# A change to a kernel

A Trainium2 kernel in raw Bass. Each change is traced through the code before it is run; then its result is given, and at the end why.

## The inputs

From the reference program:

~~~python
D_MODEL = 1024
BATCH = 1
SEQ = 256
DEPTH = 2
GDN_HEADS = 4
GDN_DK = 128
GDN_DV = 128
CONV_WIDTH = 4
GDN_CHUNK = 64
ATT_HEADS = 4
ATT_DH = 128
IDX_HEADS = 4
IDX_DH = 64
TOPK_MAX = 256
Q_BLOCK = 128
GLA_HEADS = 4
GLA_DK = D_MODEL // 2 // GLA_HEADS
GLA_DV = D_MODEL // GLA_HEADS
GLA_RANK = 16
GLA_TAU = 16.0
GLA_CHUNK = 64
N_GROUPS = 4
EXPERTS_PER_GROUP = 8
N_EXPERTS = N_GROUPS * EXPERTS_PER_GROUP
TOP_K_EXPERTS = 2
D_EXPERT = 512
MOE_BLOCK = 128
ROPE_THETA = 10000.0
EPS = 1e-6
GDN_QK = GDN_HEADS * GDN_DK
GDN_V = GDN_HEADS * GDN_DV
ATT_W = ATT_HEADS * ATT_DH
EVEN_SPLITS = [GDN_QK, GDN_QK, GDN_V, GDN_V, GDN_HEADS, GDN_HEADS,
               ATT_W, ATT_W, ATT_W, IDX_HEADS * IDX_DH, IDX_DH, IDX_HEADS]
EVEN_IN = int(sum(EVEN_SPLITS))
EVEN_MIX = GDN_V + ATT_W
ODD_SPLITS = [GLA_HEADS * GLA_DK, GLA_HEADS * GLA_DK, GLA_HEADS * GLA_DV,
              GLA_HEADS * GLA_DV, GLA_RANK]
ODD_IN = int(sum(ODD_SPLITS))
ODD_MIX = GLA_HEADS * GLA_DV
def setup_inputs(seed=0):
    out = dict(first_inputs(seed))
    for name, value in second_inputs(seed + 1).items():
        if name != "x":
            out[name + "_2"] = value
    return out
def setup_inputs(seed=0):
    import zlib
    import numpy as np
    out = dict(_drawn_inputs(seed))
    spreads = {}
    factors = {'norm_mix': 2.814,
     'gdn_dt_bias': 8.0,
     'gdn_out_norm': 6.363,
     'gla_b_gate2': 3.718,
     'gla_out_norm': 8.0,
     'router_group_b': 8.0,
     'router_exp_b': 5.638,
     'b_gate_2': 8.0,
     'b_forget_2': 64.0,
     'mla_q_norm_2': 8.0,
     'mla_kv_norm_2': 8.0,
     'conv_b_2': 5.904,
     'conv_ln_g_2': 7.117,
     'conv_ln_b_2': 8.0,
     'b_router_group_2': 8.0,
     'b_router_expert_2': 7.271}
    for name, (base, spread) in spreads.items():
        noise = np.random.default_rng([zlib.crc32(name.encode()), seed]).standard_normal(out[name].shape)
        drawn = base * np.exp(spread * noise) if base else spread * noise
        out[name] = jnp.asarray(drawn.astype(out[name].dtype))
    for name, factor in factors.items():
        out[name] = (out[name] * factor).astype(out[name].dtype)
    return out
~~~

## The kernel

This version passes the check below. Parts that the changes do not touch are left out, as marked.

~~~python
from contextlib import ExitStack
import concourse.bass as bass
import concourse.mybir as mybir
import numpy as np
ALU = mybir.AluOpType
ACT = mybir.ActivationFunctionType
F32 = mybir.dt.float32
I32 = mybir.dt.int32
U32 = mybir.dt.uint32
AX = mybir.AxisListType
P = 128
D = 1024
KD = D // P
S = 256
NT = S // P
H = 4
CH = 64
NCH = S // CH
E = 32
NG, EG = 4, 8
CAP = 64
WIN = 32
TRI = (E - 2) // 3
# ... lines 24 to 26 left out
SLOT = 4096
NP, PART = 8, 3072
# ... lines 29 to 37 left out
EARLY = ("ones", "small", "ident", "inv", "c", "norm_mix0", "ada_b0")
# ... lines 39 to 45 left out
    def rotation(half, heads, width, first=0):
# ... lines 47 to 59 left out
    half = np.zeros((P, 2, CH))
# ... lines 61 to 98 left out
def parameter_columns(a):
    c = {"c": cols(a["c"][0]), "final": cols(a["final_norm"])}
    for l in range(2):
# ... lines 102 to 104 left out
        c[f"rw{l}"] = router_columns(a["router_group_w"][l], a["router_exp_w"][l].transpose(1, 0, 2).reshape(D, E))
# ... lines 106 to 134 left out
    def due(self, name, n=1):
        if self.loops:
            assert name in self.loops[-1][0] or n == 0, f"{name} in a loop"
        self.skip(name, n)
        return self.value(name)
# ... lines 140 to 157 left out
logits_ready max_ready exp_ready probs_ready turned turned_read attn_ready attn_read
norms_read gates_ready gate_pre cums_ready decay_pre decay_ready qk_ready qkn_ready
mats_ready scales_ready tri_ready tri_read kv_ready kv_read
state_ready wstate_ready vnew_ready dstate_ready scan_out
mix_ready heads_squared heads_scaled heads_spread
# ... lines 163 to 169 stand in the diff
stored
""".split()
def build(nc, a, vec_at, vec_w, dense_at, out):
    ctx = ExitStack()
    with ctx:
        slab_words = NR * SLOT + vec_w + 2 * KD * S + 2 * S + 18517
        slab = ctx.enter_context(nc.sbuf_tensor("slab", [P, slab_words], F32))
        psum = ctx.enter_context(nc.psum_tensor("psum", [P, 8, 512], F32))
        sems = {n: ctx.enter_context(nc.semaphore(n)) for n in SIGNALS}
        for m in range(4):
            for n in ("step", "column", "row", "loaded", "up", "silu", "hid", "used"):
# ... lines 181 to 183 left out
        for s in (3, 7):
            sems[f"part{s}"] = ctx.enter_context(nc.semaphore(f"part{s}"))
        def view(at, *dims):
            n = int(np.prod(dims))
            assert 0 <= at and at + n <= slab_words, (at, dims, slab_words)
            v = slab[:, at:at + n]
            if len(dims) == 2:
                v = v.rearrange("p (a b) -> p a b", a=dims[0])
            if len(dims) == 3:
                v = v.rearrange("p (a b c) -> p a b c", a=dims[0], b=dims[1])
            return v
        ring = view(0, NR, SLOT)
        parts = view(0, NP, PART)
# ... lines 197 to 200 left out
        HO = XO + KD * S
        hT = view(HO, KD, S)
        cosM, sinM = view(HO + KD * S, S), view(HO + KD * S + S, S)
        AO = HO + KD * S + 2 * S
# ... lines 205 to 228 left out
        def sl(s, k, at=0, n=None):
            w = SLOT // k
            return ring[:, s, :].rearrange("p (k n) -> p k n", k=k)[:, :, at:at + (n or w)]
        def narrow(s, n):
            return ring[:, s, 0:KD * n].rearrange("p (k n) -> p k n", k=KD)
        def blocks(words):
            return words.rearrange("p (j g n) -> p j g n", j=2, g=3)
# ... lines 236 to 242 stand in the diff
            return [(wd[at + j], widths[j]) for j in range(first, len(widths) if last is None else last)]
        ada1 = dense_fills("ada0")[:ADA_FIRST]
        even_fills = dense_fills("even_in") + dense_fills("ada0", ADA_FIRST) + dense_fills("ada1") + dense_fills("even_out")
        gla_fills = dense_fills("gla_in") + dense_fills("gla_out")
# ... lines 247 to 253 left out
        PAIR_FREE = {1: [1, 2, 3, 4, 5, 6], 2: [1, 2, 4]}
# ... lines 255 to 260 left out
        def _(sp):
            early = max(sum(vec_at[n]) for n in EARLY)
            sp.dma_start(vec[:, 0:early], a["vec"][:, 0:early]).then_inc(sems["inputs_in"], 16)
            sp.dma_start(xT.rearrange("p k n -> p (k n)"), a["xT"]).then_inc(sems["inputs_in"], 16)
            at = [FIRST_SLOT, 0, 0]
            free = [0] * (NR * SLOT // 1024)
            def wait_free(first, size, until):
                own = range(first // 1024, (first + size) // 1024)
                need = max(free[u] for u in own)
                if need > at[2]:
                    sp.wait_ge(sems["unit_done"], need)
                    at[2] = need
                for u in own:
                    free[u] = until
                at[0] = (first + size) % (NR * SLOT)
            def fill(f, until):
                first = after(at[0], SLOT)
                wait_free(first, SLOT, until)
                src, n = f
                sp.dma_start(ring[:, first // SLOT, 0:n], src[:, 0:n]).then_inc(sems[f"slot{first // SLOT}"], 16)
            def phase(fills, free, units):
                for f, u in zip(fills, free):
                    fill(f, at[1] + u)
# ... lines 284 to 301 stand in the diff
                    phase(ada1, ADA_FREE, ADA_FIRST)
                    phase(even_fills[0:1], EVEN_FREE[0:1], 0)
                    sp.dma_start(vec[:, early:], a["vec"][:, early:]).then_inc(sems["constants_in"], 16)
                    phase(even_fills[1:], EVEN_FREE[1:], EVEN_UNITS)
# ... lines 306 to 312 left out
            for n in range(2):
                sp.wait_ge(sems["norm_ready"], (norms - 1) * KD + half * (n + 1))
                sp.dma_start(out[:, half * S * n:half * S * n + half * S],
                             xT[:, half * n:half * n + half, :].rearrange("p k n -> p (k n)")).then_inc(sems["stored"], 16)
            sp.wait_ge(sems["stored"], 32)
        PER = AO
# ... lines 319 to 325 left out
        A0 = PER + 288 + 2 * S
        assert A0 == AO + 800
        def slot(q):
            first = after(q.at, SLOT)
# ... lines 330 to 333 left out
        def part(q):
            first = after(q.at, PART)
            s = first // PART
            q.at = (first + PART) % (NP * PART)
            q.e.wait_ge(sems[PART_IN[s]], q.due(PART_IN[s], 16))
            return blocks(parts[:, s, :])
        def accumulate(out_ap, pairs):
            for n, (lhs, rhs) in enumerate(pairs):
# ... lines 342 to 357 left out
        def pe_features(u, s, src, c0, first=None, width=512):
# ... lines 359 to 378 left out
        def act_squares(q, dst, wait=True):
            for b in range(KD // 2):
# ... lines 381 to 383 left out
                A.activation(dst[:, c, :], xT[:, c, :], ACT.Square, scale=D ** -0.5).then_inc(sems["sq_ready"], 1)
# ... lines 385 to 483 left out
        def dve_router_weights(q, m, at):
            w, tmp, sums = v(ROUTER[m], KD, NG + E), view(at, KD, NG + E), view(at + 288, 2, NG + E)
            gain, shift = gains(m)
            V.tensor_tensor(tmp, w, along(shift, NG + E), ALU.mult)
            V.tensor_tensor(w, w, along(gain, NG + E), ALU.mult).then_inc(sems["dve_step"], 1)
            q.e.wait_ge(sems["dve_step"], q.due("dve_step"))
            V.tensor_reduce(sums[:, 0, :], tmp.rearrange("p k n -> p n k"), AX.X, ALU.add)
            V.tensor_reduce(sums[:, 1, :], w.rearrange("p k n -> p n k"), AX.X, ALU.add).then_inc(sems["weights_pre"], 1)
# ... lines 492 to 549 left out
        def act_token_scales(q, m, turn_banks, rbank):
# ... lines 551 to 554 left out
            A.activation(raw[0:64 + NG + E, :], psum[0:64 + NG + E, rbank, 0:S], ACT.Copy).then_inc(sems["router_read"], 1)
# ... lines 556 to 565 left out
        def pe_out(q, m, src, early, late, out_banks, turn_banks, weights_at, scales=None):
            w = [slot(q), slot(q)]
            for part in (early, late):
                if part is late:
                    q.e.wait_ge(sems["mix_ready"], q.due("mix_ready"))
                for n, b in enumerate(out_banks):
                    if part is early and n == 2 and m == 1:
                        q.e.wait_ge(sems["fill_read"], q.due("fill_read", 2))
                    for j in range(2):
                        c0 = P * (2 * (n % 2) + j)
                        for k in part:
                            ins = mm(psum[:, b, S * j:S * j + S], sl(w[n // 2], KD)[:, k, c0:c0 + P], src[:, k, :],
                                     start=(part is early and j == 0 and k == early[0]),
                                     stop=(part is late and j == 1 and k == late[-1]), skip_group_check=True)
                    if part is early and scales is not None:
                        if n == 0:
                            pe_head_sums(q, osq, 1)
                        if n == 1:
                            pe_head_rows(q, scales)
                    if part is late:
                        ins.then_inc(sems["unit_done"], 1)
                        if n == 0:
                            pe_router_weights(q, weights_at, turn_banks[2])
                        else:
                            pe_turn_tokens(q, m, n - 1, turn_banks, out_banks[0])
            pe_turn_tokens(q, m, 3, turn_banks, out_banks[0])
# ... lines 592 to 611 left out
        class Attention:
# ... lines 613 to 623 left out
            def dve_max(self, q, t, bias, op=ALU.add):
                q.e.wait_ge(sems["logits_ready"], q.due("logits_ready"))
                lg = self.lg[:, t]
# ... lines 627 to 629 left out
                V.tensor_reduce(self.nmax[:, t, :], lg, AX.X, ALU.max, negate=True).then_inc(sems["max_ready"], 1)
# ... lines 631 to 1229 left out
        def dve_delta_out(q):
# ... lines 1231 to 1236 left out
            V.tensor_tensor(mix[:, 0:H, :], mix[:, 0:H, :], banks(2, 2, H, S), ALU.mult).then_inc(sems["mix_ready"], 1)
# ... lines 1238 to 1272 left out
        gmix = view(A0 + 6144, KD, S)
# ... lines 1274 to 1321 left out
                q.e.wait_ge(sems["fill_read"], q.due("fill_read"))
# ... lines 1323 to 1328 left out
            A.activation(gr[:, 2 * c:2 * c + 2, :], banks(c % 2, 1, 2, S), ACT.Silu).then_inc(sems["fill_read"], 1)
# ... lines 1330 to 1461 left out
        def dve_gla_out(q):
            q.e.wait_ge(sems["heads_squared"], q.due("heads_squared"))
            m = gmix.rearrange("p (h i) s -> p h i s", i=2)
# ... lines 1465 to 1467 left out
            for h in (0, 2):
                q.e.wait_ge(sems["fill_read"], q.due("fill_read", 2))
# ... lines 1470 to 1480 left out
                ins.then_inc(sems["mix_ready"], 1)
        GLA_OUT, GLA_TURN = (4, 5, 0, 1), (2, 3, 6, 7)
        def pe_gla(q):
            pe_gla_in(q)
            pe_gla_att(q)
# ... lines 1486 to 1492 stand in the diff
            act_gla_out(q)
            q.skip("unit_done", 4)
        def dve_gla(q):
            q.skip("unit_done", 13)
            dve_gla_gates(q)
            dve_gla_qk(q)
            q.skip("lin_read", 4)
            dve_gla_att(q)
# ... lines 1501 to 1546 stand in the diff
               skip_group_check=True)
            mm(psum[:, rbank, 160:224], ones, over(chosen[:, 0, :], NT), start=False, stop=False, skip_group_check=True)
            mm(psum[:, rbank, 192:224], ones, chosen[:, 1, :], start=False, stop=True, skip_group_check=True)\
                .then_inc(sems["ranks_ready"], 1)
        def dve_route(q, m, rbank):
            V.memset(lg[:, :, NG + E:], OFF)
            q.e.wait_ge(sems["router_turned"], q.due("router_turned"))
            for t in range(NT):
                ins = V.scalar_tensor_tensor(out=lg[:, t, 0:NG + E], in0=psum[:, rbank, S + 40 * t:S + 40 * t + NG + E],
# ... lines 1556 to 1558 left out
            for t in range(NT):
                ins = V.max(top[:, t, 0, :], lg[:, t, E:])
            ins.then_inc(sems["dve_step"], 1)
            q.e.wait_ge(sems["dve_step"], q.due("dve_step"))
            for t in range(NT):
                ins = V.max_index(idx[:, t, 0, :], top[:, t, 0, :], lg[:, t, E:])
            ins.then_inc(sems["dve_step"], 1)
            q.e.wait_ge(sems["dve_step"], q.due("dve_step"))
            for t in range(NT):
                ins = V.tensor_scalar(pen[:, t, :], v("iota")[:, 0:NG], idx[:, t, 0, 0:1], OFF, ALU.not_equal, ALU.mult)
            ins.then_inc(sems["dve_step"], 1)
            q.e.wait_ge(sems["dve_step"], q.due("dve_step"))
            V.tensor_tensor(el.rearrange("p t (g e) -> p t g e", g=NG), lg[:, :, 0:E].rearrange("p t (g e) -> p t g e", g=NG),
                            along(pen, EG), ALU.add).then_inc(sems["dve_step"], 1)
            q.e.wait_ge(sems["dve_step"], q.due("dve_step"))
            for t in range(NT):
                ins = V.max(top[:, t, 1, :], el[:, t, :])
            ins.then_inc(sems["dve_step"], 1)
            q.e.wait_ge(sems["dve_step"], q.due("dve_step"))
            for t in range(NT):
                ins = V.max_index(idx[:, t, 1, :], top[:, t, 1, :], el[:, t, :])
            ins.then_inc(sems["dve_step"], 1)
            q.e.wait_ge(sems["dve_step"], q.due("dve_step"))
            for t in range(NT):
                ins = V.tensor_scalar(chosen[:, t, :], v("iota"), idx[:, t, 1, 0:1], None, ALU.is_equal)
            ins.then_inc(sems["dve_step"], 1)
            q.e.wait_ge(sems["dve_step"], q.due("dve_step"))
            for t in range(NT):
                ins = V.scalar_tensor_tensor(out=chosen[:, t, :], in0=v("iota"), scalar=idx[:, t, 1, 1:2], in1=chosen[:, t, :],
# ... lines 1588 to 1590 left out
            V.tensor_scalar(ntop, top[:, :, :, 0], -1.0, None, ALU.mult).then_inc(sems["route_pre"], 1)
            q.e.wait_ge(sems["ranks_ready"], q.due("ranks_ready"))
            V.tensor_tensor(rank, psum[:, rbank, 128:192].rearrange("p (t e) -> p t e", t=NT), chosen, ALU.mult)
            V.tensor_copy(counts, psum[:, rbank, 192:224]).then_inc(sems["dve_step"], 1)
            q.e.wait_ge(sems["dve_step"], q.due("dve_step"))
            V.tensor_tensor(gated, v("slots").unsqueeze(1).unsqueeze(1).broadcast_to([P, NT, 2, CAP]),
                            along(rank[:, :, 0:2], CAP), ALU.is_equal).then_inc(sems["place_ready"], 1)
        def triples_of(x):
            return x.rearrange("p (i g) -> p i g", g=3)
        def dve_windows(q, m):
            third, c3 = over(v("iota")[:, 0:3], TRI), counts[:, 2:]
            V.memset(sel[:, 0:2], 1.0)
            V.scalar_tensor_tensor(out=triples_of(key[:, 2:]), in0=triples_of(c3), scalar=4.0, in1=third, op0=ALU.mult, op1=ALU.subtract).then_inc(sems["dve_step"], 1)
            q.e.wait_ge(sems["dve_step"], q.due("dve_step"))
            V.tensor_reduce(fullest, triples_of(key[:, 2:]), AX.X, ALU.max).then_inc(sems["dve_step"], 1)
            q.e.wait_ge(sems["dve_step"], q.due("dve_step"))
            V.tensor_tensor(triples_of(sel[:, 2:]), triples_of(key[:, 2:]), along(fullest, 3), ALU.is_equal).then_inc(sems["dve_step"], 1)
            q.e.wait_ge(sems["dve_step"], q.due("dve_step"))
            V.tensor_tensor(triples_of(spot[:, 0, 2:]), triples_of(sel[:, 2:]), third, ALU.mult)
            V.scalar_tensor_tensor(out=spot[:, 1, :], in0=sel, scalar=-float(WIN), in1=counts, op0=ALU.mult, op1=ALU.add).then_inc(sems["dve_step"], 1)
            q.e.wait_ge(sems["dve_step"], q.due("dve_step"))
            V.tensor_reduce(extra_of, triples_of(spot[:, 0, 2:]), AX.X, ALU.add)
            V.tensor_reduce(most, spot[:, 1, :], AX.X, ALU.max).then_inc(sems["dve_step"], 1)
            q.e.wait_ge(sems["dve_step"], q.due("dve_step"))
            V.tensor_copy(extras, extra_of)
            V.tensor_copy(flags[:, m:m + 1], most).then_inc(sems["windows_ready"], 1)
# ... lines 1617 to 1621 left out
            V.tensor_reduce(r4[:, :, :, 0], spot[:, :, 2:].rearrange("p t (i g) -> p t i g", g=3), AX.X, ALU.max).then_inc(sems["dve_step"], 1)
            q.e.wait_ge(sems["dve_step"], q.due("dve_step"))
        def dve_window_gates(q):
            g4 = gate4.rearrange("p t (i g) -> p t i g", g=4)
            V.tensor_copy(g4[:, :, :, 1:], gates[:, :, 2:].rearrange("p t (i g) -> p t i g", g=3))
            V.tensor_tensor(spot[:, :, 2:], gates[:, :, 2:], over(sel[:, 2:], NT), ALU.mult).then_inc(sems["dve_step"], 1)
            q.e.wait_ge(sems["dve_step"], q.due("dve_step"))
            V.tensor_reduce(g4[:, :, :, 0], spot[:, :, 2:].rearrange("p t (i g) -> p t i g", g=3), AX.X, ALU.add).then_inc(sems["dve_step"], 1)
            q.e.wait_ge(sems["dve_step"], q.due("dve_step"))
        def dve_route2(q, m):
# ... lines 1632 to 1635 left out
            V.tensor_tensor(gates, chosen, ex, ALU.mult).then_inc(sems["dve_step"], 1)
            q.e.wait_ge(sems["dve_step"], q.due("dve_step"))
            V.tensor_reduce(den, gates, AX.X, ALU.add).then_inc(sems["dve_step"], 1)
            q.e.wait_ge(sems["dve_step"], q.due("dve_step"))
            V.tensor_tensor(den, den, gsum, ALU.mult).then_inc(sems["dve_step"], 1)
            q.e.wait_ge(sems["dve_step"], q.due("dve_step"))
            V.reciprocal(den, den).then_inc(sems["dve_step"], 1)
            q.e.wait_ge(sems["dve_step"], q.due("dve_step"))
            V.tensor_tensor(gates, gates, along(den, E), ALU.mult).then_inc(sems["dve_step"], 1)
            q.e.wait_ge(sems["dve_step"], q.due("dve_step"))
            dve_window_gates(q)
            V.tensor_tensor(gated, gated, along(gates[:, :, 0:2], CAP), ALU.mult).then_inc(sems["gated_ready"], 1)
# ... lines 1648 to 1650 left out
        def dve_place(q, i):
            V.tensor_tensor(place.rearrange("p t (g n) -> p t g n", g=4), v("slots")[:, 0:WIN].unsqueeze(1).unsqueeze(1).broadcast_to([P, NT, 4, WIN]),
                            along(windows_of(rank4, i), WIN), ALU.is_equal).then_inc(sems["place_ready"], 1)
        def dve_gated(q, i):
            V.tensor_tensor(gated.rearrange("p t a b -> p t (a b)").rearrange("p t (g n) -> p t g n", g=4),
                            place.rearrange("p t (g n) -> p t g n", g=4), along(windows_of(gate4, i), WIN), ALU.mult)\
                .then_inc(sems["gated_ready"], 1)
            q.e.wait_ge(sems["gated_ready"], q.due("gated_ready"))
# ... lines 1659 to 1665 left out
        def pe_gather(q, spots):
            q.e.wait_ge(sems["place_ready"], q.due("place_ready"))
            for k in range(KD):
                ins = accumulate(banks(2, 2, KD, P)[:, k, :], [(xN[:, t, P * k:P * k + P], spots[:, t, :]) for t in range(NT)])
                if k % 4 == 3:
                    ins.then_inc(sems["gathered"], 1)
        def pe_scatter(q, first, last, begin=False):
            for c in range(first, last):
                ins = mm(y[:, c, :], ysl[:, P * c:P * c + P], gatedT, start=begin and c % 2 == 0, stop=False, skip_group_check=True)
            return ins
        def pe_pair(q, kind):
            if kind == 1:
                for n in range(2):
                    for half in range(2):
                        w = slot(q)
                        if n == 0 and half == 1:
                            q.e.wait_ge(sems["xg_ready"], q.due("xg_ready"))
                        for i in range(KD // 2):
                            k = half * (KD // 2) + i
                            for e in range(2):
                                ins = mm(psum[CAP * e:CAP * e + CAP, n, :], xg[:, k, CAP * e:CAP * e + CAP],
# ... lines 1687 to 1689 left out
            else:
                for half in range(2):
                    w = slot(q)
                    if half == 1:
                        q.e.wait_ge(sems["xg_ready"], q.due("xg_ready"))
                    for i in range(KD // 2):
                        k = half * (KD // 2) + i
                        for e in range(2):
                            ins = mm(psum[CAP * e:CAP * e + CAP, 0, :], xg[:, k, CAP * e:CAP * e + CAP], sl(w, KD)[:, e * (KD // 2) + i, :],
                                     start=(k == 0), stop=(k == KD - 1), skip_group_check=True)
                    ins.then_inc(sems["unit_done"], 1)
            pe_gather(q, place)
            fc = 4 if kind == 1 else 2
            pe_turn_hidden(q, fc)
            q.e.wait_ge(sems["hidT_ready"], q.due("hidT_ready"))
            q.e.wait_ge(sems["xg_half"], q.due("xg_half"))
            w = slot(q)
            for half in range(2):
                if half == 1:
                    pe_turn_gates(q)
                    q.e.wait_ge(sems["xg_ready"], q.due("xg_ready"))
                    if kind == 1:
                        w = slot(q)
                for f in range(fc):
                    for e in range(2):
# ... lines 1715 to 1718 left out
                        ins = mm(psum[CAP * e:CAP * e + CAP, 2 + half, :], hidT[:, f, CAP * e:CAP * e + CAP], rhs,
                                 start=(f == 0), stop=(f == fc - 1), skip_group_check=True)
                ins.then_inc(sems["unit_done"], 1)
        def pe_turn_hidden(q, fc):
            q.e.wait_ge(sems["hid_ready"], q.due("hid_ready"))
            for f in range(fc):
                ins = nc.tensor.transpose(psum[:, 0, P * f:P * f + P], hid[:, P * f:P * f + P], ident)
            ins.then_inc(sems["hid_turned"], 1)
        def pe_turn_gates(q):
            q.e.wait_ge(sems["gated_ready"], q.due("gated_ready"))
            for t in range(NT):
                ins = nc.tensor.transpose(psum[:, 1, P * t:P * t + P], gated[:, t].rearrange("p a b -> p (a b)"), ident)
# ... lines 1731 to 1741 stand in the diff
                        k = 2 * s + j
                        for g in (1, 2, 3, 0):
                            ins = mm(psum[WIN * g:WIN * g + WIN, n, :], xg[:, k, WIN * g:WIN * g + WIN], weights_of(w, j, g, extra),
                                     start=(k == 0), stop=(k == KD - 1), skip_group_check=True)
                    ins.then_inc(sems["unit_done"], 1)
            q.e.wait_ge(sems["half_ready"], q.due("half_ready"))
            q.e.wait_ge(sems["results_ready"], q.due("results_ready"))
            if not last:
                pe_gather(q, place)
            if kind == 2:
                q.e.wait_ge(sems["gatedT_ready"], q.due("gatedT_ready"))
            pe_scatter(q, 0, KD // 2, begin)
            fc = 4 if kind == 1 else 2
            pe_turn_hidden(q, fc)
            pe_scatter(q, KD // 2, KD, begin)
            q.e.wait_ge(sems["hidT_ready"], q.due("hidT_ready"))
            if not last:
                q.e.wait_ge(sems["xg_half"], q.due("xg_half"))
            pe_triple_down(q, fc, 0, extra)
            pe_turn_gates(q)
            if last and kind == 1:
# ... lines 1763 to 1776 stand in the diff
                        ins = mm(psum[WIN * g:WIN * g + WIN, 2 + half, :], hidT[:, f, WIN * g:WIN * g + WIN], weights_of(w, j, g, extra),
                                 start=(f == 0), stop=(f == fc - 1), skip_group_check=True)
                ins.then_inc(sems["unit_done"], 1)
        def act_gathered(q, m):
            gain, shift = gains(m)
            q.e.wait_ge(sems["gathered"], q.due("gathered"))
            q.skip("gathered")
            for k in range(KD // 2):
                ins = A.activation(xg[:, k, :], banks(2, 1, 4, P)[:, k, :], ACT.Identity, scale=gain[:, k:k + 1], bias=shift[:, k:k + 1])
            ins.then_inc(sems["xg_half"], 1)
        def dve_gathered(q, m):
            gain, shift = gains(m)
            q.e.wait_ge(sems["gathered"], q.due("gathered", 2))
            for k in range(KD // 2, KD):
                ins = V.tensor_scalar(xg[:, k, :], banks(3, 1, 4, P)[:, k - 4, :], gain[:, k:k + 1], shift[:, k:k + 1], ALU.mult, ALU.add)
            ins.then_inc(sems["xg_ready"], 1)
        def act_pass(q, m, kind, pair=False, last=False):
# ... lines 1794 to 1797 left out
            A.activation(sil[:, 0:f], psum[:, 0, 0:f], ACT.Silu).then_inc(sems["silu_ready"], 1)
            if not last:
                act_gathered(q, m)
            q.e.wait_ge(sems["hid_turned"], q.due("hid_turned"))
            A.activation(hidT[:, 0:f // P, :], banks(0, 1, f // P, P), ACT.Copy).then_inc(sems["hidT_ready"], 1)
            q.e.wait_ge(sems["unit_done"], q.due("unit_done", down))
            A.activation(ysl[:, 0:512], psum[:, 2, :], ACT.Copy).then_inc(sems["half_ready"], 1)
            q.skip("unit_done", 1 if pair or kind == 2 else 2)
        def dve_hidden(q, kind, units):
            f = 512 if kind == 1 else 256
            q.e.wait_ge(sems["unit_done"], q.due("unit_done", units))
            q.e.wait_ge(sems["silu_ready"], q.due("silu_ready"))
            up = psum[:, 1, :] if kind == 1 else psum[:, 0, f:2 * f]
            V.tensor_tensor(hid[:, 0:f], up, sil[:, 0:f], ALU.mult).then_inc(sems["hid_ready"], 1)
        def dve_gates_turned(q):
            q.e.wait_ge(sems["gated_turned"], q.due("gated_turned"))
            V.tensor_copy(gatedT, psum[:, 1, 0:S]).then_inc(sems["gatedT_ready"], 1)
# ... lines 1815 to 1819 left out
        def dve_triple(q, m, kind, i, last=False):
# ... lines 1821 to 1829 left out
        def dve_results(q, units):
            q.e.wait_ge(sems["unit_done"], q.due("unit_done", units))
            V.tensor_copy(ysl[:, 512:], psum[:, 3, :]).then_inc(sems["results_ready"], 1)
        BODY = {1: 2, 2: 4}
        def pe_experts(q, m, src, kind):
            n = BODY[kind]
            passes = (TRI - 2) // n
            per = {n: 48 for n in PART_IN}
            per.update(gatedT_ready=n, half_ready=n, results_ready=n, hid_ready=n, hidT_ready=n, xg_half=n, xg_ready=n, gated_ready=n, place_ready=n)
            pe_pair(q, kind)
            q.e.wait_ge(sems["windows_ready"], q.due("windows_ready"))
# ... lines 1841 to 1859 left out
        def pe_finish(q, m, kind, extra):
            q.e.wait_ge(sems["half_ready"], q.due("half_ready"))
            q.e.wait_ge(sems["gatedT_ready"], q.due("gatedT_ready"))
            pe_scatter(q, 0, 2).then_inc(sems["sum_done"], 1)
            pe_scatter(q, 2, 4).then_inc(sems["sum_done"], 1)
            if kind == 1:
# ... lines 1866 to 1868 left out
                q.e.wait_ge(sems["results_ready"], q.due("results_ready"))
                pe_scatter(q, 4, 6).then_inc(sems["sum_done"], 1)
                pe_scatter(q, 6, 8).then_inc(sems["sum_done"], 1)
            else:
                pe_sum_turn(q, 0)
                q.e.wait_ge(sems["results_ready"], q.due("results_ready"))
                pe_scatter(q, 4, 6).then_inc(sems["sum_done"], 1)
                pe_sum_turn(q, 1)
                pe_scatter(q, 6, 8).then_inc(sems["sum_done"], 1)
# ... lines 1878 to 1893 left out
        def dve_sum(q, m, b):
            q.e.wait_ge(sems["sum_done"], q.due("sum_done"))
# ... lines 1896 to 1942 left out
        def act_experts(q, m, kind):
# ... lines 1944 to 1954 left out
            q.e.wait_ge(sems["windows_ready"], q.due("windows_ready"))
            act_over(q.e, m, 4 if kind == 1 else 2)
            act_pass(q, m, kind, last=True)
        def dve_experts(q, m, kind):
# ... lines 1959 to 1976 left out
            q.e.wait_ge(sems["windows_ready"], q.due("windows_ready"))
# ... lines 1978 to 1981 left out
        def pe_over(pe, m, src, fc, gates_turned, first_read, results_read):
            ahead = 1 if m < 2 else 0
            landed = 160
            with pe.If(pe.value_load(flags[0:1, m:m + 1]) > WIN):
                pe.wait_ge(sems["gatedT_ready"], gates_turned)
                pe.wait_ge(sems["half_ready"], first_read)
                pe.wait_ge(sems["results_ready"], results_read)
# ... lines 1989 to 1994 left out
                with pe.Fori(0, E) as e:
# ... lines 1996 to 1999 left out
                    for f in range(fc):
                        pe.wait_ge(over_sem(m, "loaded"), e * (landed * fc) + landed * (f + 1))
# ... lines 2002 to 2005 left out
                        pe.wait_ge(over_sem(m, "hid"), e * fc + (f + 1))
# ... lines 2007 to 2009 left out
        def act_over(act, m, fc):
            with act.If(act.value_load(flags[0:1, m:m + 1]) > WIN):
                with act.Fori(0, E * fc) as n:
                    act.wait_ge(over_sem(m, "up"), n + 1)
                    A.activation(over_sil, psum[:, 0, 0:S], ACT.Silu).then_inc(over_sem(m, "silu"), 1)
        def dve_over(dve, m, fc):
            base, ahead = (KD, 1) if m < 2 else (0, 0)
            with dve.If(dve.value_load(flags[0:1, m:m + 1]) > WIN):
# ... lines 2018 to 2032 left out
                with dve.Fori(0, E) as e:
# ... lines 2034 to 2036 left out
                    V.tensor_copy(over_gate, psum[:, 1, 0:S]).then_inc(over_sem(m, "step"), 1)
                    dve.wait_ge(over_sem(m, "step"), e * (1 + fc) + (base + 3))
                    for f in range(fc):
                        dve.wait_ge(over_sem(m, "silu"), e * fc + (f + 1))
                        V.tensor_tensor(over_sil, over_sil, over_gate, ALU.mult).then_inc(over_sem(m, "step"), 1)
                        dve.wait_ge(over_sem(m, "step"), e * (1 + fc) + (base + 4 + f))
                        V.tensor_tensor(over_hid, psum[:, 0, S:2 * S], over_sil, ALU.mult).then_inc(over_sem(m, "hid"), 1)
                dve.wait_ge(over_sem(m, "used"), E * fc + 1)
        def pool_over(pool, m, fc):
            kind, l = (1, m) if fc == 4 else (2, m - 2)
            pair, triples = a[f"pairs{kind}"][l], a[f"triples{kind}"][l]
            def bring(dst, src):
                pool.dma_start(dst, src).then_inc(over_sem(m, "loaded"), 16)
            pool.wait_ge(sems["windows_ready"], m + 1)
            with pool.If(pool.value_load(flags[0:1, m:m + 1]) > WIN):
                for e in range(2):
                    for f in range(fc):
                        pool.wait_ge(over_sem(m, "used"), e * fc + (f + 1))
# ... lines 2055 to 2067 left out
                with pool.Fori(0, TRI) as i:
                    for g in range(3):
                        for f in range(fc):
                            pool.wait_ge(over_sem(m, "used"), i * (3 * fc) + ((2 + g) * fc + f + 1))
# ... lines 2072 to 2081 left out
        def pe_moe(q, m, src, kind, rbank):
# ... lines 2083 to 2095 left out
            q.e.wait_ge(sems["xg_half"], q.due("xg_half"))
# ... lines 2097 to 2138 left out
        merged = view(MA0 + 2048, KD, S)
# ... lines 2140 to 2249 left out
                q.e.wait_ge(sems["fill_read"], q.due("fill_read", n))
# ... lines 2251 to 2259 left out
            ins.then_inc(sems["fill_read"], 1)
# ... lines 2261 to 2444 left out
        def dve_fox(q):
            q.e.wait_ge(sems["fox_row"], q.due("fox_row", 2))
            for t in range(NT):
                q.e.wait_ge(sems["logits_ready"], q.due("logits_ready"))
                x = fox.lg[:, t]
# ... lines 2450 to 2455 left out
        MIX2_OUT, MIX2_TURN = (0, 1, 2, 3), (4, 5, 6, 7)
        def pe_merge(q, l):
# ... lines 2458 to 2460 left out
            for half in range(2):
# ... lines 2462 to 2468 left out
                for j in range(4):
# ... lines 2470 to 2474 left out
                    for n in range(4):
                        ins = accumulate(banks(4 + 2 * (j % 2), 2, 4, S)[:, n, :],
                                         [(sl(br[n // 2], 4)[:, 2 * (n % 2) + k, P * dc:P * dc + P], ys[:, 2 * n + k, :])
                                          for k in range(2)])
# ... lines 2479 to 2485 stand in the diff
            q.e.wait_ge(sems["fill_read"], q.due("fill_read", sum(len(f) for f in FILL.values())))
            for j in range(4):
                A.activation(gts[:, j], gts[:, j], ACT.Sigmoid).then_inc(sems["gts_ready"], 1)
            q.skip("unit_done", 4)
# ... lines 2490 to 2501 left out
        def dve_merge(q, l):
            q.skip("lin_read", 9)
            q.skip("unit_done", 16)
            for half in range(2):
                if half == 1:
                    q.skip("unit_done", 8)
                for j in range(4):
# ... lines 2509 to 2514 left out
                    ins = V.tensor_reduce(merged[:, dc, :], pr.rearrange("p n s -> p s n"), AX.X, ALU.add)
                    ins.then_inc(sems["gts_read" if dc < KD - 1 else "mix_ready"], 1)
            dve_router_weights2(q, 2 + l, MIX2_TURN[2])
            dve_residual(q, 2 + l, MIX2_OUT, MIX2_TURN)
# ... lines 2519 to 2542 left out
        def dve_mix2(q, l):
            q.skip("unit_done", 16)
            dve_conv2(q, l)
            dve_mla_norm(q, l)
            dve_forget(q, l)
            dve_rotate(q)
            dve_mla(q)
# ... lines 2550 to 2556 stand in the diff
            q = Engine(pe)
            q.at = FIRST_SLOT
            q.ada = q.ada_read = 0
            q.ada_bank = None
            q.e.wait_ge(sems["inputs_in"], q.due("inputs_in", 64))
            for l in range(2):
# ... lines 2563 to 2570 left out
                pe_moe(q, l, hT, 1, (EVEN_OUT, GLA_OUT)[l][0])
            for l in range(2):
                pe_mix2(q, l)
                pe_moe(q, 2 + l, xT, 2, MIX2_OUT[0])
        @block.scalar
        def _(act):
            q = Engine(act)
            q.ada, q.ada_bank = 0, None
            for j, n in enumerate(("positions", "positions_2")):
# ... lines 2580 to 2586 left out
            for l in range(2):
# ... lines 2588 to 2593 left out
                act_moe(q, l, 1, (EVEN_TURN, GLA_TURN)[l], (EVEN_OUT, GLA_OUT)[l][0])
            for l in range(2):
                act_mix2(q, l)
                act_moe(q, 2 + l, 2, MIX2_TURN, MIX2_OUT[0])
                act_affine(q, xT, w2("ln2_g_2", l), w2("ln2_b_2", l))
        @block.vector
        def _(dve):
# ... lines 2601 to 2605 left out
            for l in range(2):
# ... lines 2607 to 2617 left out
                dve_moe(q, l, 1, (EVEN_OUT, GLA_OUT)[l][0])
# ... lines 2619 to 2637 left out
def dense_blocks(a):
    even, gla = a["even_w_in"][0], a["gla_w_in"][0]
    blocks = {f"ada{l}": halves(a["ada_w"][l], 0, 6 * D) for l in range(2)}
# ... lines 2641 to 2655 left out
def expert_blocks(a):
# ... lines 2657 to 2660 left out
    parts = lambda w: up(w)[:, 0:2].reshape(2, 2, P, 2, KD // 2, 512).transpose(0, 3, 2, 1, 4, 5).reshape(2, 2, P, SLOT)
    half = lambda w: down(w)[:, 0:2].reshape(2, 2, P, 4, 2, 512).transpose(0, 4, 2, 1, 3, 5).reshape(2, 2, P, SLOT)
# ... lines 2663 to 2675 left out
    vec_at, at = {}, 0
# ... lines 2677 to 2680 left out
    for name, blocks in dense_blocks(inputs).items():
# ... lines 2682 to 2696 left out
~~~

## The check

Each version is built for the chip and then run in the instruction-level simulator with its race detector on. The run must end, and the outputs must be finite and agree with the reference within bounds. A version can fail by a data race, a semaphore race, a deadlock, NaN or inf, wrong values, a read of memory that it has not written, or a refusal by the build. The simulator fills memory that was never written with NaN and refuses most reads of bytes that still belong to an earlier tile. The race detector takes semaphore waits and drains, with what follows from them, as order. Queue order serves between TensorE's matmuls and transposes, except in the row-tile case below; on another engine it does not order a compute instruction's write after an earlier compute instruction's read, whatever the distance. It also counts as data races, when nothing orders them, two engines on one PSUM bank and 32-partition quadrant, reads included; two matmuls from different row tiles of one tiling mode into one bank and quadrant; and two Pool instructions in which different Q7 cores both read or both write the same 16 partitions, the cores being counted from each operand's start partition. A wait on an engine's compute instruction covers its earlier compute instructions. Most reads of SBUF or PSUM bytes last written under another tensor's name are refused, padding included.

## Change 1, to the kernel above

~~~diff
--- before.py
+++ after.py
@@ -163,7 +163,7 @@
 exp_arg exp_done gq_ready att_ready att_read
 weights_pre weights_sum weights_ready spread_ready spread_root scale_ready rows_ready rows_read
 router_ready router_read router_turned route_pre route_exp route_done tokens_turned tokens_ready ranks_ready place_ready
-extra_in windows_ready gathered xg_half xg_ready half_ready silu_ready hid_ready hid_turned hidT_ready results_ready gated_ready gated_turned gatedT_ready sum_done
+early0_in early1_in early2_in windows_ready gathered xg_half xg_ready half_ready silu_ready hid_ready hid_turned hidT_ready results_ready gated_ready gated_turned gatedT_ready sum_done
 mla_norm sb_pre sb_soft sb_rev sb_prob
 fox_gate fox_cum fox_row convg_ready gate_read
 branch_read gts_read gts_ready fill_read
@@ -236,7 +236,9 @@
         PART_IN = ("slot0", "slot1", "slot2", "part3", "slot3", "slot4", "slot5", "part7")
         def after(at, size):
             return -(-at // size) * size % (NR * SLOT)
-        EXTRA = view(AO + 800 + 13824, PART)
+        EARLY_AT = tuple(AO + 800 + at for at in (0, 3072, 13152))
+        EARLY_LAST = {1: 4, 2: 5}
+        MIXED = (1, 3, 4, 5)
         wd = a["dense"]
         def dense_fills(name, first=0, last=None):
             at, widths = dense_at[name]
@@ -284,18 +286,26 @@
                 at[1] += units
             def experts(l, kind):
                 pair, triples = a[f"pairs{kind}"][l], a[f"triples{kind}"][l]
-                for j, u in enumerate(PAIR_FREE[kind]):
+                early, ring_fill = len(EARLY_AT), 0
+                def early_fills():
+                    sp.wait_ge(sems["mix_ready"], MIXED[2 * (kind - 1) + l])
+                    for j, to in enumerate(EARLY_AT):
+                        sp.dma_start(view(to, PART), triples[0, j]).then_inc(sems[f"early{j}_in"], 16)
+                for u, j in zip(PAIR_FREE[kind], range(len(PAIR_FREE[kind]))):
+                    if ring_fill == EARLY_LAST[kind]:
+                        early_fills()
                     fill((pair[j], SLOT), at[1] + u)
+                    ring_fill += 1
                 at[1] += PAIR_UNITS[kind]
                 n = TRI_UNITS[kind]
                 for i in range(TRI):
-                    for j in range(n):
-                        if i == 0 and j == n - 1:
-                            sp.dma_start(EXTRA, triples[i, j]).then_inc(sems["extra_in"], 16)
-                        else:
-                            first = after(at[0], PART)
-                            wait_free(first, PART, at[1] + j + 1)
-                            sp.dma_start(parts[:, first // PART, :], triples[i, j]).then_inc(sems[PART_IN[first // PART]], 16)
+                    for j in range(early if i == 0 else 0, n):
+                        if ring_fill == EARLY_LAST[kind]:
+                            early_fills()
+                        first = after(at[0], PART)
+                        wait_free(first, PART, at[1] + j + 1)
+                        sp.dma_start(parts[:, first // PART, :], triples[i, j]).then_inc(sems[PART_IN[first // PART]], 16)
+                        ring_fill += 1
                     at[1] += n
             for l in range(2):
                 if l == 0:
@@ -1486,7 +1496,7 @@
             pe_gla_scan(q)
             pe_gla_out(q)
             q.e.wait_ge(sems["mix_ready"], q.due("mix_ready"))
-            pe_out(q, 1, gmix, range(H), range(H, KD), GLA_OUT, GLA_TURN, A0)
+            pe_out(q, 1, gmix, range(H), range(H, KD), GLA_OUT, GLA_TURN, A0 + 17300)
         def act_gla(q):
             act_gla_in(q)
             act_gla_keys(q)
@@ -1501,46 +1511,46 @@
             dve_gla_scan(q)
             dve_gla_out(q)
             dve_coef(q, 1, v("norm_ffn1"))
-            dve_router_weights(q, 1, A0)
+            dve_router_weights(q, 1, A0 + 17300)
             dve_router_weights2(q, 1, GLA_TURN[2])
             dve_residual(q, 1, GLA_OUT, GLA_TURN)
-        xN = view(A0 + 4608, NT, D)
-        xg = view(A0 + 6656, KD, P)
-        sil = view(A0 + 7680, 512)
-        hid = view(A0 + 8192, 512)
-        raw = view(A0 + 7680, S)
-        hidT = view(A0 + 8704, 4, P)
-        ysl = view(A0 + 9216, D)
-        gated = view(A0 + 10240, NT, 2, CAP)
-        gatedT = view(A0 + 10496, S)
-        lg = view(A0 + 10752, NT, 40)
-        top = view(A0 + 10832, NT, 2, 8)
-        idx = view(A0 + 10864, NT, 2, 8).bitcast(U32)
-        ntop = view(A0 + 10900, NT, 2)
-        gsum, gexp = view(A0 + 10904, NT), view(A0 + 10906, NT, NG)
-        den = view(A0 + 10916, NT)
-        pen = view(A0 + 10920, NT, NG)
-        el = view(A0 + 10928, NT, E)
-        ex = view(A0 + 10992, NT, E)
-        gates = view(A0 + 11056, NT, E)
-        extras = view(A0 + 11160, TRI).bitcast(I32)
-        chosen = view(A0 + 11184, NT, E)
-        rank = view(A0 + 11248, NT, E)
-        most = view(A0 + 11312, 1)
-        counts = view(A0 + 11316, E)
-        extra_of = view(A0 + 11390, TRI)
-        fullest = view(A0 + 11400, TRI)
-        spot = view(A0 + 11412, NT, E)
-        place = view(A0 + 11520, NT, P)
-        rank4, gate4 = (view(A0 + 11776 + 4 * TRI * NT * j, NT, 4 * TRI) for j in range(2))
-        sel, key = view(A0 + 11936, E), view(A0 + 11968, E)
+        xN = view(A0 + 6144, NT, D)
+        xg = view(A0 + 8192, KD, P)
+        sil = view(A0 + 9216, 512)
+        hid = view(A0 + 9728, 512)
+        raw = view(A0 + 9216, S)
+        hidT = view(A0 + 10240, 4, P)
+        ysl = view(A0 + 10752, D)
+        gated = view(A0 + 11776, NT, 2, CAP)
+        gatedT = view(A0 + 12032, S)
+        lg = view(A0 + 16224, NT, 40)
+        top = view(A0 + 16304, NT, 2, 8)
+        idx = view(A0 + 16336, NT, 2, 8).bitcast(U32)
+        ntop = view(A0 + 16372, NT, 2)
+        gsum, gexp = view(A0 + 16376, NT), view(A0 + 16378, NT, NG)
+        den = view(A0 + 16388, NT)
+        pen = view(A0 + 16392, NT, NG)
+        el = view(A0 + 16400, NT, E)
+        ex = view(A0 + 16464, NT, E)
+        gates = view(A0 + 16528, NT, E)
+        extras = view(A0 + 16632, TRI).bitcast(I32)
+        chosen = view(A0 + 16656, NT, E)
+        rank = view(A0 + 16720, NT, E)
+        most = view(A0 + 16784, 1)
+        counts = view(A0 + 16788, E)
+        extra_of = view(A0 + 16862, TRI)
+        fullest = view(A0 + 16872, TRI)
+        spot = view(A0 + 16884, NT, E)
+        place = view(A0 + 12288, NT, P)
+        rank4, gate4 = (view(A0 + 16960 + 4 * TRI * NT * j, NT, 4 * TRI) for j in range(2))
+        sel, key = view(A0 + 17120, E), view(A0 + 17152, E)
         flags = view(PER + 88, 4).bitcast(I32)
-        over_w13 = view(A0 + 13824, 2, KD, P)
-        over_w2 = view(A0 + 15872, D)
-        over_col = view(A0 + 16896, NT)
-        over_gate = view(A0 + 16900, S)
-        over_sil, over_hid = view(A0 + 17156, S), view(A0 + 17412, S)
-        over_gates = view(A0 + 12000, NT, E)
+        over_w13 = view(A0, 2, KD, P)
+        over_w2 = view(A0 + 2048, D)
+        over_col = view(A0 + 3072, NT)
+        over_gate = view(A0 + 3076, S)
+        over_sil, over_hid = view(A0 + 3332, S), view(A0 + 3588, S)
+        over_gates = view(A0 + 17184, NT, E)
         def pe_ranks(q, rbank):
             q.e.wait_ge(sems["route_done"], q.due("route_done"))
             mm(psum[:, rbank, 128:192], v("cum"), chosen.rearrange("p a b -> p (a b)"), start=True, stop=False,
@@ -1731,11 +1741,16 @@
             ins.then_inc(sems["gated_turned"], 1)
         def weights_of(w, j, g, extra):
             return w[:, j, g - 1, :] if g > 0 else w[:, j, bass.ds(extra, 1), :].rearrange("p a n -> p (a n)")
+        def early_part(q, j):
+            if j >= len(EARLY_AT):
+                return part(q)
+            q.e.wait_ge(sems[f"early{j}_in"], q.due(f"early{j}_in", 16))
+            return blocks(view(EARLY_AT[j], PART))
         def pe_triple(q, kind, i, begin=False, last=False):
             extra = q.e.value_load(extras[0:1, i:i + 1] if isinstance(i, int) else extras[0:1, bass.ds(i, 1)], min_val=0, max_val=2)
             for n in range(2 if kind == 1 else 1):
                 for s in range(KD // 2):
-                    w = part(q)
+                    w = early_part(q, 4 * n + s) if begin else part(q)
                     if n == 1 and s == 0:
                         q.e.wait_ge(sems["gatedT_ready"], q.due("gatedT_ready"))
                     for j in range(2):
@@ -1763,14 +1778,10 @@
                 return extra
             if not last:
                 q.e.wait_ge(sems["xg_ready"], q.due("xg_ready"))
-            pe_triple_down(q, fc, 1, extra, begin)
-        def pe_triple_down(q, fc, half, extra, aside=False):
+            pe_triple_down(q, fc, 1, extra)
+        def pe_triple_down(q, fc, half, extra):
             for s in range(fc // 2):
-                if aside and s == fc // 2 - 1:
-                    q.e.wait_ge(sems["extra_in"], q.due("extra_in", 16))
-                    w = blocks(EXTRA)
-                else:
-                    w = part(q)
+                w = part(q)
                 for j in range(2):
                     f = 2 * s + j
                     for g in (1, 2, 3, 0):
@@ -2479,7 +2490,7 @@
                     ins.then_inc(sems["unit_done"], 1)
                 q.skip("gate_read", 2)
             q.e.wait_ge(sems["gts_read"], q.due("gts_read", 6))
-            pe_out(q, 2 + l, merged, range(KD - 2), range(KD - 2, KD), MIX2_OUT, MIX2_TURN, A0)
+            pe_out(q, 2 + l, merged, range(KD - 2), range(KD - 2, KD), MIX2_OUT, MIX2_TURN, A0 + 17300)
             q.skip("gts_read")
         def act_merge(q, l):
             b = w2("b_gate_2", l)
@@ -2550,7 +2561,7 @@
             dve_forget2(q)
             dve_sb(q)
             dve_fox(q)
-            dve_router_weights(q, 2 + l, A0)
+            dve_router_weights(q, 2 + l, A0 + 17300)
             dve_merge(q, l)
         @block.tensor
         def _(pe):
~~~

### Trace

1. Hunks in diff order.
 - SIGNALS: `extra_in` goes; `early0_in`, `early1_in`, `early2_in` come.
 - `EXTRA` goes; `EARLY_AT`, `EARLY_LAST`, `MIXED` come.
 - `experts` on SP: three triple parts of pass 0 go to fixed SBUF regions behind a `mix_ready` wait; ring fills start at j = 3.
 - `pe_gla`, `dve_gla`: router scratch moves from `A0` to `A0 + 17300`.
 - MoE and overflow views move.
 - `early_part` comes; `pe_triple` uses it if `begin`; `pe_triple_down` loses `aside`.
 - `pe_merge`, `dve_mix2`: router scratch moves to `A0 + 17300`.

2. Does everything fit? The printed offsets give `AO = HO + KD * S + 2 * S`, and the slab total ends in 18517, consistent with `AO + 18517` as its end. That makes A0-relative space 17717 words. Router scratch is 288 + 72 = 360 words, 17300..17660. Early parts are 0..3072, 3072..6144 and 13152..16224. The last view, `over_gates`, is 17184..17248. All are inside, and `view` asserts it. The slab does not grow, so no byte sum is due.

3. Do the moved views overlap each other?
 - xN 6144..8192, xg ..9216, sil ..9728, hid ..10240, hidT ..10752, ysl ..11776, gated ..12032, gatedT ..12288, place ..12544.
 - lg 16224..16304, top ..16336, idx ..16368, ntop 16372..16376, gsum, gexp ..16386, den 16388..16390, pen 16392..16400, el ..16464, ex ..16528, gates ..16592, extras 16632..16642, chosen 16656..16720, rank ..16784, most 16784, counts 16788..16820, extra_of 16862..16872, fullest 16872..16882, spot 16884..16948.
 - rank4 and gate4 are 80 words each: 16960..17040..17120; sel ..17152, key ..17184.
 No pair meets. `raw` aliases `sil` at 9216 as it did at 7680. The third early part ends exactly where lg begins. Disjoint.

4. Overflow tiles: over_w13 0..2048, over_w2 ..3072, over_col 3072..3074, over_gate 3076..3332, over_sil ..3588, over_hid ..3844. These alias early parts 0 and 1. PE reads those parts in triple 0. `pe_over` is entered later in PE order and waits on `half_ready` and `results_ready`. Pool first waits `over_sem(m, "used")` at 1; the first increment is left out, but DVE's final `E * fc + 1` shows one increment beyond the hidden units, an opening grant. The DVE and ACT overflow work comes after the body passes and before the final pass, and ACT's also waits for `up`. No printed line puts overflow writes before triple 0's reads.

5. Which count does SP wait for? Even: `dve_delta_out` increments `mix_ready` once and PE's late part waits once, total 1. GLA: `for h in (0, 2)` increments twice, and PE waits once before `pe_out` and once inside, total 3. Each mix2 increments at `dc == KD - 1` only: 4, then 5. `MIXED = (1, 3, 4, 5)` indexed by `2 * (kind - 1) + l` gives the final count of each layer.

6. Can SP's wait deadlock? `mix_ready` comes after the mixer's weights, and the phases queue those before `experts`. Kind 1: four pair fills go out, then `ring_fill == 4` fires once inside the pair loop; the triple loop starts at 6 and never matches. Kind 2: three pair fills, j = 3 and j = 4, then the early DMAs before j = 5. If j = 3 or 4 needs an output-weight slot, it waits for `unit_done` from `pe_out`, which needs `mix_ready` but none of the early parts. PE reaches triple 0 only afterwards. No cycle.

7. PE and SP order in the ring. Kind 1 pass 0 has 2 * 4 up parts and 2 * 2 down parts, 12: `early_part(q, 4 * n + s)` takes 0, 1, 2 early, then s = 3 and all of n = 1 through `part`, then four down parts. Ring: 9, and SP's j = 3..11 is 9. Kind 2: 4 + 2 = 6, ring 3, and SP's j = 3..5. The old ring count was one short of the total because of `EXTRA`; both sides drop that. A body pass group is 24 parts (2 * 12 or 4 * 6), 3 turns of 8 parts, so `per` at 48 still holds, and `q.at` returns to its start. `unit_done` still rises once per s, early ones included, so `at[1] + j + 1` names the right unit. Middle passes keep `early if i == 0 else 0` = 0.

8. Shared part semaphores after the phase shift: part 1 (3072..6144) uses slot1 (4096..8192); part 2 uses slot2 and overlaps it at 8192..9216; part 5 (15360..18432) meets slot4; part 6 (18432..21504) meets slot5. Each fill on a shared name therefore overlaps its predecessor's memory and goes through `wait_free`. The changed starting part does not create two fills in flight on one semaphore.

9. Early semaphores: 16 per layer each, PE due 16, 32, 48, 64. The next layer's DMA follows a later `mix_ready`, which depends on PE work after the previous read. Ordered.

10. Does xN overwrite mixer output still being read? `gmix` is 6144..8192, now exactly xN; before, only 512 words met, gmix k = 0 and 1, both early operands. xN[:, 1] now covers k = 4..7, late operands, and PE turns tokens of block 0 after n = 1, before n = 2 and 3. If xN were written block by block, this would race. Evidence against: `GLA_TURN` holds four separate banks apart from `GLA_OUT`, and `act_token_scales` takes all turn banks together with the router bank and writes `raw`, old 7680..7936, already on top of gmix k = 6, a late operand. Scaling tokens by a whole-row norm needs every block. The xN write itself is left out; the printed lines favour it coming after all late matmuls.

11. Do early DMAs hit live mixer data? In GLA, gmix lies between the regions, and the router scratch at 17300 lies above. DVE's reads of other mixer tiles precede the increment. For even, `mix` and its router address are left out; for mix2, `merged = view(MA0 + 2048, KD, S)` has an unseen MA0. Neither can be shown to meet 0..6144 or 13152..16224. Moving scratch out of A0 in exactly GLA and mix2 agrees with clearing those regions.

12. In mix2, scratch at 17300 is written before `dve_merge`; whether another engine still reads there is left out. The operands are F32 SBUF on DVE, and the DMA is a plain 128-partition load. Legal.

13. Weighing: counts, ring positions and printed layouts agree. The riskiest accesses are the xN aliasing of `gmix` and early DMAs landing at `mix_ready` beside late matmuls. GLA's offsets and `MIXED` close the second for GLA; token scaling likely closes the first. The forecast is a pass, with a data race from an unseen mixer tile as the main alternative.

Verdict before the run: it passes the check (chance of passing: 66 in 100).

### Result

The version passed the check. It also gave the right result on a Trainium2 chip.

## Why change 1 passed

A near version failed with a data race:

~~~text
RaceCondition: Single-core race (core 0)
WRITE(slab) without proper synchronization with prior op READ(slab) which is DVE instruction #489, but this WRITE is only synchronized with DVE instructions through #488. The current op is SDMA packets on HWDGE queue of SP (qSPDynamicHW) engines 0,1,2,3,4,5,6,7,8,9,10,11,12,13,14,15 (#177 on engine 0).
[cut]
~~~

From that version to this one:

~~~diff
--- before.py
+++ after.py
@@ -239,4 +239,5 @@
         EARLY_AT = tuple(AO + 800 + at for at in (0, 3072, 13152))
         EARLY_LAST = {1: 4, 2: 5}
+        MIXED = (1, 3, 4, 5)
         wd = a["dense"]
         def dense_fills(name, first=0, last=None):
@@ -288,5 +289,5 @@
                 early, ring_fill = len(EARLY_AT), 0
                 def early_fills():
-                    sp.wait_ge(sems["mix_ready"], 2 * (kind - 1) + l + 1)
+                    sp.wait_ge(sems["mix_ready"], MIXED[2 * (kind - 1) + l])
                     for j, to in enumerate(EARLY_AT):
                         sp.dma_start(view(to, PART), triples[0, j]).then_inc(sems[f"early{j}_in"], 16)
~~~

The place most easily broken is the release of the three early fills. They go into SBUF that the mixer uses, so `sp.wait_ge(sems["mix_ready"], ...)` must stand for the end of that layer's mixer.

The code gives the rule: the threshold is the running count of increments, not of layers. `dve_delta_out` adds one, `dve_gla_out` adds one in each trip of `for h in (0, 2)`, and each `dve_merge` adds one at its last `dc`. The final counts are 1, 3, 4 and 5, as in `MIXED = (1, 3, 4, 5)`.

The near version waited for `2 * (kind - 1) + l + 1`, that is 1, 2, 3 and 4. In the GLA layer, 2 is met after the first head pair, while the second still reads. In the next two layers, 3 and 4 are counts already reached before that layer's merge ends.

The message fits: an SDMA write from the SP queue is ordered with DVE only through #488, while DVE #489 reads the slab. The GLA layer is likely the one met, with #488 carrying the first of its two increments; the message does not name the layer or buffer.

The larger count also covers the earlier DVE compute instructions, since by the stated check a wait on an engine's compute instruction covers its earlier compute instructions.

The trace in hindsight. The forecast was right. Step 5 decided it: it recounted `mix_ready` as 1, 3, 4, 5 and matched `MIXED`, the very line the near version lacks. Step 10's order of the xN write against late matmuls, step 11's even and mix2 tile positions, step 4's opening grant and step 12's other readers at `A0 + 17300` rested on left-out lines or inference. The pass settles the doubts of steps 10, 11 and 12 for the simulated run, and the chip gave the right result. Whether the overflow branches of step 4 were taken is not shown, so that step stays inferred.

To carry over. When a DMA into reused scratch is released by a cumulative semaphore, count the increments of every earlier phase, loop trips included, and check that the threshold is the last increment of the phase that must have ended.
